# A change to a kernel

A Trainium2 kernel in raw Bass. Each change is traced through the code before it is run; then its result is given, and at the end why.

## The inputs

From the reference program:

~~~python
D_MODEL = 1024
BATCH = 1
SEQ = 256
DEPTH = 2
GRID_W = 64
CTX_LEN = 256
RET_HEADS = 4
RET_DK = 128
RET_DV = 256
RET_CHUNK = 128
RET_GAMMA_EXP0 = 5
NA_HEADS = 8
NA_DH = 64
NA_KH_MAX = 8
NA_KW = 16
FOU_GROUPS = 4
FOU_DG = 128
N_BRANCH = 3
D_FF = 2816
ROPE_BASE = 10000.0
LN_EPS = 1e-6
RET_QK_W = RET_HEADS * RET_DK
RET_V_W = RET_HEADS * RET_DV
NA_W = NA_HEADS * NA_DH
FOU_W = FOU_GROUPS * FOU_DG
SPLIT_SIZES = (RET_QK_W, RET_QK_W, RET_V_W, RET_V_W, NA_W, NA_W, NA_W, FOU_W, N_BRANCH * D_MODEL)
SPLIT_POINTS = tuple(sum(SPLIT_SIZES[:i + 1]) for i in range(len(SPLIT_SIZES) - 1))
D_IN = sum(SPLIT_SIZES)
DEEPNORM_ALPHA = (2 * DEPTH) ** 0.25
DEEPNORM_BETA = (8 * DEPTH) ** -0.25
kernel_name = 'hybrid_retention_natten_fnet_prefix_trunk'
~~~

The reference program's inputs, by name, type and shape:

~~~text
x: float32 [1, 256, 1024]
c: float32 [1, 1024]
ctx: float32 [1, 256, 1024]
c_ctx: float32 [1024]
ada_w: float32 [2, 1024, 9216]
ada_b: float32 [2, 9216]
ln_w: float32 [2, 3, 1024]
ln_b: float32 [2, 3, 1024]
ffa_w1: float32 [2, 1024, 2816]
ffa_w3: float32 [2, 1024, 2816]
ffa_w2: float32 [2, 2816, 1024]
mix_w_in: float32 [2, 1024, 8192]
ret_decay_logit: float32 [2, 2, 4]
ret_gn_w: float32 [2, 1024]
ret_gn_b: float32 [2, 1024]
ret_w_out: float32 [2, 1024, 1024]
na_rpb: float32 [2, 8, 15, 31]
na_w_out: float32 [2, 512, 1024]
fou_w_out: float32 [2, 512, 1024]
mix_w_o: float32 [2, 1024, 1024]
ffb_w1: float32 [2, 1024, 2816]
ffb_w3: float32 [2, 1024, 2816]
ffb_w2: float32 [2, 2816, 1024]
~~~

## The kernel

This version passes the check below. Parts that the changes do not touch are left out, as marked.

~~~python
import itertools
from contextlib import ExitStack
import concourse.bass as bass
from concourse import mybir
F32 = mybir.dt.float32
F32R = mybir.dt.float32r
ALU = mybir.AluOpType
ACT = mybir.ActivationFunctionType
AXX = mybir.AxisListType.X
P = 128
D = 1024
KD = D // P
SEQ = CTX = 256
TOK = SEQ + CTX
NT = TOK // P
LT = SEQ // P
DEPTH = 2
FF = 2816
KF = FF // P
GRID_W = 64
ROWS = SEQ // GRID_W
RH, DK, DV = 4, 128, 256
NH, DH = 8, 64
FG = 4
RPB_R, RPB_C = 15, 31
TAB = 128
# ... lines 27 to 30 left out
RING = 4
TAIL = RING
UN = 1024
SUBS = 3 * DEPTH
AR = 2
HEAD = 7
FFN_ADA = (0,) * HEAD + (2, 2, 2, 2, 0) * 3 + (0,) * HEAD
LAST_ADA = (1,) * KD + (0,) * (KF - KD)
N_FIRST = KD
# ... lines 40 to 44 left out
def ret_steps(l):
    first = [(r, 0, SEQ) for r in (*range(KD), *range(12, 16), *range(8, 12))]
# ... lines 47 to 77 left out
def trunk(nc, io, out):
    AT = plan()
    END = AT["end"]
    ctx = ExitStack()
    with ctx:
        def sem(name):
            return ctx.enter_context(nc.semaphore(name))
        def sb(name, shape, dt=F32, scope=ctx):
            return scope.enter_context(nc.sbuf_tensor(name, shape, dt))
        ps = ctx.enter_context(nc.psum_tensor("ps", [P, 8, 512], F32))
        adaT = sb("adaT", [P, DEPTH, 72])
        modT = sb("modT", [P, 2, 2, KD, 2])
        ident = sb("ident", [P, P])
        swap = sb("swap", [P, P])
        ropeC = sb("ropeC", [P, SEQ])
        ropeS = sb("ropeS", [P, SEQ])
        wmask = sb("wmask", [P, GRID_W])
        mean256 = sb("mean256", [P, P])
        gnw = sb("gnw", [P, DEPTH, KD])
        gnb = sb("gnb", [P, DEPTH, KD])
        lgt = sb("lgt", [P, DEPTH * 2 * RH])
        small = sb("small", [P, 6, DEPTH * 2 * RH])
        c2 = sb("c2", [P, 2, KD])
        st = sb("st", [P, 2, 2, 12])
# ... lines 102 to 107 left out
        c2s = nms[:].rearrange("p (a b) -> p a b", a=2)
        x = sb("x_res", [P, NT, D])
        raw = sb("raw", [P, RING, UN])
        wh = sb("wh", [P, RING, UN], F32R)
        wl = sb("wl", [P, RING, UN], F32R)
        hh = sb("hh", [P, KD, TOK], F32R)
        hl = sb("hl", [P, KD, TOK], F32R)
        araw = sb("araw", [P, AR, D])
# ... lines 116 to 121 stand in the diff
            lnw, lnb = sb("lnw", [P, D], scope=s), sb("lnb", [P, D], scope=s)
            tA, tB = sb("tA", [P, 2, D], scope=s), sb("tB", [P, 2, D], scope=s)
            adarow = tA[0:72, 1, 0:2 * P].rearrange("p (l c) -> p l c", l=DEPTH)
            pad = tA[0:NH * RPB_R, 0, 0:DEPTH * TAB].rearrange("p (l c) -> p l c", l=DEPTH)
        with Scope() as s:
            rv = sb("rv", [P, NT, RH * DV], scope=s)
# ... lines 128 to 166 left out
                ol = sb("ol", [P, KD, TOK], F32R, scope=s)
        tab = nc.dram_tensor("rpb_table", [DEPTH, NH, RPB_R, TAB], F32).ap()
        loaded = [sem(f"loaded{i}") for i in range(RING)]
# ... lines 170 to 176 stand in the diff
        gbias_in, first_mm, ada_mm, mod_taken, gate_ready, mods_ready = [sem(n) for n in ("gbias_in", "first_mm", "ada_mm", "mod_taken", "gate_ready", "mods_ready")]
        y_tile, ln_in, post_stat, post_rstd, x_ready = [sem(n) for n in ("y_tile", "ln_in", "post_stat", "post_rstd", "x_ready")]
        pre_stat, pre_rstd, pre_norm, h_turned, h_mod, h_hi, h_lo = [
            sem(n) for n in ("pre_stat", "pre_rstd", "pre_norm", "h_turned", "h_mod", "h_hi", "h_lo")]
        y_half, h_mod_vec = sem("y_half"), sem("h_mod_vec")
        ff_sig, ff_gate, ff_mul = sem("ff_sig"), sem("ff_gate"), sem("ff_mul")
        stage_hi, stage_lo = sem("stage_hi"), sem("stage_lo")
        in_copied, rv_copied, nv_copied = sem("in_copied"), sem("rv_copied"), sem("nv_copied")
        rg_sig, rg_silu = sem("rg_sig"), sem("rg_silu")
        rope_mm, rope_done = sem("rope_mm"), sem("rope_done")
        dec_arg, dec_exp, dec_ready = sem("dec_arg"), sem("dec_exp"), sem("dec_ready")
        rv_tile, nv_tile, r_score, r_prob, r_out, r_sq, r_raw, r_var, r_vare, r_rstd, r_spread, r_taken, r_fin = [
            sem(n) for n in ("rv_tile", "nv_tile", "r_score", "r_prob", "r_out", "r_sq", "r_raw", "r_var", "r_vare", "r_rstd", "r_spread", "r_taken", "r_fin")]
        f_one, f_onec, f_two, f_hi, f_lo = [sem(n) for n in ("f_one", "f_onec", "f_two", "f_hi", "f_lo")]
        bias_in = [sem(f"bias_in{i}") for i in range(4)]
        bias_masked, nq_zero, nv_zero, nq_copied = [sem(n) for n in ("bias_masked", "nq_zero", "nv_zero", "nq_copied")]
        n_score, n_max, n_exp, n_norm, n_turn, n_turnc, n_out, n_hi, n_lo = [
            sem(n) for n in ("n_score", "n_max", "n_exp", "n_norm", "n_turn", "n_turnc", "n_out", "n_hi", "n_lo")]
        o_hi, o_lo = sem("o_hi"), sem("o_lo")
        g_sig, g_sum = sem("g_sig"), sem("g_sum")
        dve_step, pool_step = sem("dve_step"), sem("pool_step")
        stored = sem("stored")
        def tiles(i):
            return NT if i < SUBS - 2 else LT
        def htiles(i):
            return NT if i < SUBS - 1 else LT
        def post0(i):
            return sum(tiles(j) for j in range(i))
        def pre0(i):
# ... lines 206 to 212 stand in the diff
            return VEC_TILES.index((i, t)) + 1
        def eps_vec(which, i, t):
            return (i >= SUBS - 2 and t < LT) if which == 0 else (i, t) in VEC_TILES
# ... lines 216 to 247 left out
        N_CONST = 9
# ... lines 249 to 274 left out
        ada_ops = list(itertools.accumulate((chunk_streams(s, w) for i in range(-1, SUBS) for s, w in chunks(i) for _ in range(KD)),
# ... lines 276 to 285 left out
        def _(sp):
            def unit(u, src):
                if u >= N_FIRST + RING:
                    sp.wait_ge(w_split, u - RING + 1)
                elif u >= RING:
                    sp.wait_ge(unit_done, u - RING + 1)
                s = u % RING
                k = src.shape[1]
                sp.dma_start(raw[:, s, :].rearrange("p (k n) -> p k n", k=k), src).then_inc(loaded[s], 16)
            def ada_load(i, n):
                s, w = chunks(i)[n // KD]
                kt, m = n % KD, ada0(i) + n
                if m >= AR:
                    sp.wait_ge(ada_step, ada_ops[m - AR + 1])
                sp.dma_start(araw[:, m % AR, :], io["ada_w"][s // 3, kt * P:(kt + 1) * P, bass.ds((s % 3 * 3 + w) * D, D)])\
                  .then_inc(ada_loaded[m % AR], 16)
            def gate_bias(i):
                if i:
                    sp.wait_ge(gate_ready, gate_halves(i))
                c = (i % 3 * 3 + 2) * D
# ... lines 306 to 316 stand in the diff
                    sp.wait_ge(g_sum, 5 + 40 * (i // 3 + 1))
                elif i >= 1:
                    sp.wait_ge(x_ready, post0(i))
                sp.dma_start(lnw[:], io["ln_w"][i // 3, i % 3].partition_broadcast(P)).then_inc(ln_in, 16)
                sp.dma_start(lnb[:], io["ln_b"][i // 3, i % 3].partition_broadcast(P)).then_inc(ln_in, 16)
            def ffn(i):
# ... lines 323 to 329 stand in the diff
                for q, (p, lo, hi) in enumerate(ffn_steps(i)):
                    unit(u + 2 * q, rows(w1, p * P, P))
                    upto = min(n_ada, sum(pace[:max(q - 4, 0)]) + AR)
                    for n in range(issued, upto):
# ... lines 334 to 339 stand in the diff
                for q in range(KF * (2 if both(i) else 1)):
                    k0 = q % KF
                    unit(u + q, w2[k0 * P:(k0 + 1) * P, :].rearrange("(k p) n -> p k n", p=P))
            def mixer(l):
                i = 3 * l + 1
                win = io["mix_w_in"][l]
# ... lines 346 to 366 left out
                for h in range(4, NH):
                    sp.wait_ge(n_max, n0[l] + len(n_items[l]) // 4 * (h // 2 - 2) + 3 + h % 2)
# ... lines 369 to 388 left out
            sp.wait_ge(x_ready, post0(SUBS - 1) + 1)
            sp.dma_start(out[0, 0:P, :], x[:, 0, :]).then_inc(stored, 16)
            for h in range(2):
                sp.wait_ge(x_ready, post0(SUBS - 1) + 2 + h)
                sp.dma_start(out[0, P:2 * P, h * 512:(h + 1) * 512], x[:, 1, h * 512:(h + 1) * 512]).then_inc(stored, 16)
            sp.wait_ge(stored, 16 * 3)
        @block.scalar
        def _(act):
            A = nc.scalar
            def rounded(u):
                if u >= END:
                    return
                s = u % RING
                act.wait_ge(loaded[s], 16 * (u // RING + 1))
                act.wait_ge(unit_done, u - RING + 1)
                A.activation(wh[:, s, :], raw[:, s, :], ACT.Copy).then_inc(w_rounded, 1)
            def normalise(i, t):
                act.wait_ge(pre_rstd, pre0(i) + t + 1)
                if t >= LT:
                    act.wait_ge(h_lo, pre0(i) + t - LT + 1)
                A.activation(tB[:, t % 2], x[:, t], ACT.Identity, scale=mv[:, 1, t, 2:3],
# ... lines 410 to 415 stand in the diff
                s = t // LT
                for k in range(KD):
                    ins = A.activation(tB[:, t % 2, k * P:(k + 1) * P], y[:, k], ACT.Identity, scale=modT[:, i % 2, 1, k, s:s + 1],
                                       bias=modT[:, i % 2, 0, k, s:s + 1])
                ins.then_inc(h_mod, 1)
                act.wait_ge(h_mod, act_modulated(i, t))
                high(i, t)
            def high(i, t):
                if (i, t) in VEC_TILES:
                    act.wait_ge(h_mod_vec, vec_modulated(i, t))
                A.activation(hh[:, :, t * P:(t + 1) * P], tB[:, t % 2].rearrange("p (k n) -> p k n", k=KD),
                             ACT.Copy).then_inc(h_hi, 1)
            def stage(i, u, src, n, q):
                sh_ = (stage_m if i % 3 == 1 else stage_f)[0]
                half, k0 = divmod(q, n)
                if q >= TAIL:
                    act.wait_ge(unit_done, u + q - TAIL + 1)
# ... lines 433 to 436 left out
                A.activation(sh_[:, q % TAIL], src[:, k0, half * SEQ:(half + 1) * SEQ], ACT.Copy).then_inc(stage_hi, 1)
            def down(i, u, src, n):
                for q in range(TAIL, n * (2 if both(i) else 1)):
                    rounded(u + q)
                    stage(i, u, src, n, q)
                    if n == KF and both(i):
# ... lines 443 to 448 left out
                        if q == n + 16:
                            modulate(i + 1, 1)
            def begin(i, u):
                if i and i % 3 != 2 and both(i - 1):
                    for j in range(RING):
                        rounded(u + j)
# ... lines 455 to 463 stand in the diff
                        normalise(i, 0)
                    for j in range(n):
                        rounded(u + j)
                    if not both(i - 1):
                        normalise(i, 0)
                    modulate(i, 0)
                    high(i, 1)
                    for j in range(n, RING):
                        rounded(u + j)
                    return
                modulate(i, 0)
                modulate(i, 1)
            def ffn(i):
                u, m = AT["w13", i], ff0(i)
# ... lines 478 to 490 stand in the diff
                    rounded(v + 4)
# ... lines 492 to 501 stand in the diff
                if RH * l + h >= 1:
                    act.wait_ge(dec_ready, RH * l + h)
                A.activation(dec[:, h % 2, 0:2], dec[:, h % 2, 0:2], ACT.Exp)
                A.activation(dec2[:], dist[:, 2], ACT.Exp, scale=small[:, 5, f:f + 1])
                A.activation(dec[:, h % 2, 2:4], dist[:, 3], ACT.Exp, scale=small[:, 5, b:b + 1]).then_inc(dec_exp, 1)
            def retention(l):
# ... lines 508 to 511 left out
                for t, (h, s) in enumerate(items):
# ... lines 513 to 518 left out
                    A.activation(rq2[:, t % 2], y, ACT.Square).then_inc(r_sq, 1)
                    A.copy(kq[:, h::4, s * SEQ:(s + 1) * SEQ], y).then_inc(r_raw, 1)
            def attention(l, N):
                items, b = n_items[l], n0[l]
                per = len(items) // NH
                for t in range(len(items) + 5):
                    if 3 <= t < len(items) + 3:
# ... lines 526 to 531 left out
                        A.copy(o[:, :, ::-1] if items[v][1] == 0 else o, y).then_inc(n_turnc, 1)
# ... lines 533 to 552 left out
            def mixer(l):
# ... lines 554 to 603 left out
                for t in range(NT):
                    act.wait_ge(*((nv_tile, (NT - 1) * l + t + 1) if t < NT - 1 else (unit_done, u + 4)))
# ... lines 606 to 611 left out
                def gate(v, mm, w):
                    act.wait_ge(unit_done, v + 2 * w + 1)
                    act.wait_ge(g_sum, 40 * l + 5 * mm + 2 * w + 1)
                    A.activation(sg[:, w, 0:N], ps[:, (0 if mm else 7, 2, 5)[w], 0:N], ACT.Sigmoid).then_inc(g_sig, 1)
                for mm in range(KD):
# ... lines 617 to 623 left out
                    rounded(v + 8)
                    if mm == KD - 1:
                        act.wait_ge(unit_done, v + 4)
                        for q in range(TAIL):
                            stage(i, AT["wo", l], rgz, KD, q)
                    gate(v, mm, 2)
# ... lines 630 to 661 stand in the diff
                mixer(l)
                begin(3 * l + 2, AT["w13", 3 * l + 2])
                ffn(3 * l + 2)
                if 3 * l + 3 < SUBS:
                    begin(3 * l + 3, AT["w13", 3 * l + 3])
        @block.gpsimd
        def _(pool):
            G = nc.gpsimd
            steps = [0]
            def link(ins):
                steps[0] += 1
                ins.then_inc(pool_step, 1)
                pool.wait_ge(pool_step, steps[0])
            def rstd(which, i, t, done):
# ... lines 676 to 684 left out
                G.tensor_scalar(m[:, 3:4], m[:, 3:4], -1.0, None, ALU.mult).then_inc(done, 1)
# ... lines 686 to 721 left out
        def _(dve):
            V = nc.vector
            steps = [0]
            def link(ins):
                steps[0] += 1
                ins.then_inc(dve_step, 1)
                dve.wait_ge(dve_step, steps[0])
            def f(ap):
                return ap.bitcast(F32)
            def split(u):
                if u >= END:
                    return
                dve.wait_ge(w_rounded, u + 1)
                s = u % RING
                V.tensor_tensor(wl[:, s, :], raw[:, s, :], f(wh[:, s, :]), ALU.subtract).then_inc(w_split, 1)
            def ada(i, n):
                s, w = chunks(i)[n // KD]
                kt, m = n % KD, ada0(i) + n
                dve.wait_ge(ada_loaded[m % AR], 16 * (m // AR + 1))
                for st in range(chunk_streams(s, w)):
                    c = c2[:, st, kt:kt + 1]
                    if kt == 0:
                        if m:
                            dve.wait_ge(ada_mm, ada_sums(i) + (0, gate_halves(i + 1) - gate_halves(i), gate_halves(i + 1) - gate_halves(i) + mod_sums(i))[n // KD])
                        ins = V.tensor_scalar(acc[:, st], araw[:, m % AR], c, None, ALU.mult)
                    else:
                        dve.wait_ge(ada_step, ada_ops[m - 1] + st + 1)
                        ins = V.scalar_tensor_tensor(out=acc[:, st], in0=araw[:, m % AR], scalar=c, in1=acc[:, st], op0=ALU.mult, op1=ALU.add)
                    ins.then_inc(ada_step, 1)
# ... lines 751 to 757 left out
            def take_mods(s, w, bank, scale):
                ns = htiles(s) // LT
                c = s % 3 * 3 * KD + w * KD
                y = ps[:, bank, w * 2 * KD:(w + 1) * 2 * KD].rearrange("p (k s) -> p k s", k=KD)
                b = adaT[:, s // 3, c:c + KD].unsqueeze(2).broadcast_to([P, KD, ns])
                V.scalar_tensor_tensor(out=modT[:, s % 2, w, :, 0:ns], in0=y[:, :, 0:ns], scalar=scale, in1=b, op0=ALU.mult,
                                       op1=ALU.add).then_inc(mods_ready, 1)
# ... lines 765 to 790 left out
            def stats(src, which, i, t, done):
                for k in range(2):
                    ins = V.bn_stats(st[:, which, t % 2, 6 * k:6 * k + 6], src[:, k * 512:(k + 1) * 512])
                link(ins)
                moments(which, i, t, done)
# ... lines 796 to 816 left out
            def normalise(i, t):
                dve.wait_ge(pre_rstd, pre0(i) + t + 1)
                dve.wait_ge(pre_norm, pre0(i) + t)
                V.tensor_scalar(tB[:, t % 2], x[:, t], mv[:, 1, t, 0:1], mv[:, 1, t, 2:3], ALU.subtract, ALU.mult).then_inc(pre_norm, 1)
            def modulate(i, t):
                dve.wait_ge(mods_ready, 2 * (i + 1))
                dve.wait_ge(h_turned, pre0(i) + t + 1)
                b = h_bank(i, t)
                y = ps[:, b:b + 2].rearrange("p a n -> p (a n)").rearrange("p (k n) -> p k n", k=KD)
                s = t // LT
                for k in range(KD):
                    ins = V.tensor_scalar(tB[:, t % 2, k * P:(k + 1) * P], y[:, k], modT[:, i % 2, 1, k, s:s + 1],
                                          modT[:, i % 2, 0, k, s:s + 1], ALU.mult, ALU.add)
                ins.then_inc(h_mod_vec, 1)
            def residual(i, t):
# ... lines 832 to 836 left out
                else:
                    dve.wait_ge(unit_done, u + n * (1 + t // LT))
# ... lines 839 to 843 left out
            def front(i, t):
# ... lines 845 to 848 left out
                for h in range(n):
                    w = slice(h * D // n, (h + 1) * D // n)
                    V.scalar_tensor_tensor(out=x[:, t, w], in0=a[:, w], scalar=mv[:, 0, t, 2:3], in1=lnb[:, w], op0=ALU.mult,
                                           op1=ALU.add).then_inc(x_ready, 1)
                if i < SUBS and t < htiles(i):
                    dve.wait_ge(x_ready, post0(i - 1) + t + 1)
                    stats(x[:, t], 1, i, t, pre_stat)
            def rest(i, t):
                dve.wait_ge(h_hi, pre0(i) + t + 1)
                V.tensor_tensor(hl[:, :, t * P:(t + 1) * P], tB[:, t % 2].rearrange("p (k n) -> p k n", k=KD),
# ... lines 859 to 869 stand in the diff
                dve.wait_ge(adab_copied, 1)
                for l in range(DEPTH):
# ... lines 872 to 885 stand in the diff
                    for j in range(RING):
                        split(u + j)
                    return
# ... lines 889 to 910 left out
            def down(i, u, src, n):
                for q in range(TAIL, n * (2 if both(i) else 1)):
# ... lines 913 to 916 left out
                    if both(i):
# ... lines 918 to 928 left out
                        if k0 == 18:
                            rest(i + 1, 1)
            def ffn(i):
                u, m = AT["w13", i], ff0(i)
                B, steps = in_banks(i), ffn_steps(i)
                n_ada, n = KD * len(chunks(i)), 0
                pace, gate_step = (FFN_ADA, 12) if i + 1 < SUBS else (LAST_ADA, 9)
# ... lines 936 to 948 stand in the diff
                    if q >= len(steps) - TAIL:
                        stage(i, g, KF, q - (len(steps) - TAIL))
# ... lines 951 to 957 stand in the diff
                    dve.wait_ge(unit_done, v + 2)
                    V.tensor_tensor(g[:, p, lo:hi], sgb, ps[:, B[2 * j + 1], lo:hi], ALU.mult).then_inc(ff_mul, 1)
                    if q == gate_step:
# ... lines 961 to 964 left out
                        turned_mods(i, (q - 17) // 5)
                    for _ in range(pace[q]):
                        ada(i, n)
# ... lines 968 to 973 stand in the diff
                V.tensor_tensor(rq2[:, j % 2, 0], ps[:, bank, 0:SEQ], ropeS[:], ALU.mult)
                link(V.tensor_tensor(t, t, ropeC[:], ALU.mult))
                V.tensor_tensor(t, t, rq2[:, j % 2, 0], ALU.add).then_inc(rope_done, 1)
            def dec_first(l, h):
# ... lines 978 to 980 left out
                V.scalar_tensor_tensor(out=d, in0=dist[:, 1], scalar=small[:, 5, bb:bb + 1], in1=d, op0=ALU.mult,
                                       op1=ALU.add).then_inc(dec_arg, 1)
# ... lines 983 to 986 left out
            def retention(l):
                items, b = r_items[l], r0[l]
                per = len(items) // RH
                def probs(t):
                    h, s = items[t]
                    if t % per == 0:
                        dve.wait_ge(dec_exp, RH * l + h + 1)
                        V.tensor_tensor(dec[:, h % 2, 2:4], dec[:, h % 2, 2:4], dec2[:], ALU.add).then_inc(dec_ready, 1)
# ... lines 995 to 1000 left out
                    V.scalar_tensor_tensor(out=rp[:, t % 2, 0:n], in0=y, scalar=float(DK ** -0.5), in1=dec[:, h % 2, 0:n],
                                           op0=ALU.mult, op1=ALU.mult).then_inc(r_prob, 1)
                def variance(t):
                    dve.wait_ge(r_var, b + t + 1)
                    V.tensor_scalar(rve[:, t % 4], ps[:, 6, 0:LT], EPS, None, ALU.add).then_inc(r_vare, 1)
# ... lines 1006 to 1074 left out
            def mixer(l):
# ... lines 1076 to 1078 left out
                for n, slot in enumerate(ret_slots(l)):
# ... lines 1080 to 1095 left out
                    dst = rgz[:, r, lo:hi] if r < KD else kq[:, r - KD, lo:hi]
# ... lines 1097 to 1147 left out
                for mm in range(KD):
                    v, q = u + 5 * mm, 5 + 40 * l + 5 * mm
                    z = rgz[:, mm, 0:N]
                    def gated(w, out, bank, uu):
                        dve.wait_ge(g_sig, 3 + 24 * l + 3 * mm + w + 1)
                        dve.wait_ge(unit_done, v + uu)
                        V.tensor_tensor(out, sg[:, w, 0:N], ps[:, bank, 0:N], ALU.mult).then_inc(g_sum, 1)
# ... lines 1155 to 1159 left out
                    for n, (w, bank) in enumerate(((1, 3), (2, 4))):
# ... lines 1161 to 1167 left out
                        V.tensor_tensor(z, z, sg[:, w, 0:N], ALU.add).then_inc(g_sum, 1)
# ... lines 1169 to 1175 left out
                    for n in range(MERGE_PACE[l][mm]):
                        ada(i, MERGE_ADA + sum(MERGE_PACE[l][:mm]) + n)
                down(i, AT["wo", l], rgz, KD)
            dve.sem_inc(ff_mul, 2)
            dve.sem_inc(in_copied, 4)
# ... lines 1181 to 1203 stand in the diff
                mixer(l)
                begin(3 * l + 2, AT["w13", 3 * l + 2])
                ffn(3 * l + 2)
                begin(3 * l + 3, AT["w13", 3 * l + 3] if 3 * l + 3 < SUBS else END)
        @block.tensor
        def _(pe):
            T = nc.tensor
# ... lines 1211 to 1216 left out
            def form_a(u, bank, src, n, kts=KD, row=0, last=True, n0=0, src_at={}):
# ... lines 1218 to 1220 left out
                for kt in range(kts):
                    if kt in src_at:
                        pe.wait_ge(*src_at[kt])
                    c = (row + kt) * P
                    ins = three(ps[:, bank, n0:n], (wh[:, s, c:c + P], wl[:, s, c:c + P]),
                                (src[0][:, kt, n0:n], src[1][:, kt, n0:n]), kt == 0, kt == kts - 1)
                if last:
                    ins.then_inc(unit_done, 1)
# ... lines 1229 to 1238 stand in the diff
                    T.matmul(ps[:, banks[h], :], mean256[:], acc[:, st, h * 512:(h + 1) * 512], start=True, stop=True).then_inc(ada_mm, 1)
            def ada_mods(i, w, bank):
                pe.wait_ge(ada_step, ada_ops[ada0(i) + (w + (2 if i >= 0 else 1)) * KD])
                for k in range(KD):
                    for st in range(htiles(i + 1) // LT):
                        c = 2 * (w * KD + k) + st
                        ins = T.matmul(ps[:, bank, c:c + 1], acc[:, st, k * P:(k + 1) * P], mean256[:, 0:1], start=True, stop=True)
                ins.then_inc(ada_mm, 1)
            def ada_turns(i, w):
                pe.wait_ge(ada_step, ada_ops[ada0(i) + (w + 2) * KD])
# ... lines 1249 to 1251 left out
                ins.then_inc(ada_mm, 1)
            def mixer_turn(i, w, st):
                pe.wait_ge(ada_step, ada_ops[ada0(i) + (w + 2) * KD])
# ... lines 1255 to 1260 left out
                ins.then_inc(ada_mm, 1)
            def turn(i, t):
                b = h_bank(i, t)
                pe.wait_ge(pre_norm, pre0(i) + t + 1)
                for k in range(KD):
                    ins = T.transpose(ps[:, b + k // 4, (k % 4) * P:(k % 4 + 1) * P], tB[:, t % 2, k * P:(k + 1) * P], ident[:])
                ins.then_inc(h_turned, 1)
            def down(i, u, n):
# ... lines 1269 to 1283 left out
                for q in range(total - TAIL):
# ... lines 1285 to 1301 left out
                    ins.then_inc(unit_done, 1)
                t0 = LT if both(i) else 0
                for t in range(t0, t0 + LT):
                    if t > t0 and not both(i):
                        for h in range(2):
                            for q in range(total - TAIL, total):
                                ins = product(q, t, last=q == total - 1, hs=(h,))
                                if h:
                                    ins.then_inc(unit_done, 1)
# ... lines 1311 to 1313 left out
                    for q in range(total - TAIL, total):
# ... lines 1315 to 1317 left out
                        if t > t0:
                            ins.then_inc(unit_done, 1)
                        elif q == total - 1:
                            ins.then_inc(y_tile, 1)
            def ffn(i):
# ... lines 1323 to 1325 left out
                if i % 3 == 2:
                    turn(i, 0)
                    turn(i, 1)
                pe.wait_ge(h_lo, pre0(i) + LT)
                for q, (p, lo, hi) in enumerate(ffn_steps(i)):
                    v, j = u + 2 * q, q % 2
                    if hi == TOK and lo == 0:
                        pe.wait_ge(h_lo, pre0(i + 1))
                    pe.wait_ge(ff_mul, m + q + 1)
                    form_a(v, B[2 * j], src, hi, n0=lo)
                    if htiles(i) == NT and q in ((1, 2) if i == 0 else (3, 5)):
                        turn(i, q + 1 if i == 0 else 2 + q // 4)
                    if q == gate_step:
                        for st in range(streams(i)):
                            b0 = free_bank(i, st)
                            ada_gates(i, st, (b0, b0 + 1))
                    if i + 1 < SUBS and q == 17:
                        pe.wait_ge(gate_ready, gate_halves(i + 1))
                        ada_turns(i, 0)
                    if i + 1 < SUBS and q == 22:
                        pe.wait_ge(mods_ready, 2 * i + 3)
# ... lines 1347 to 1349 left out
                if i + 1 < SUBS:
                    pe.wait_ge(mods_ready, 2 * (i + 2))
                down(i, AT["w2", i], KF)
            def token_form(u, n, width_, tile_done, order, banks_free, between={}):
                kt_per = UN // width_
                def product(k, t):
                    s = (u + k) % RING
                    for kk in range(kt_per):
                        kt = k * kt_per + kk
# ... lines 1359 to 1364 left out
                for k in range(n - TAIL):
# ... lines 1366 to 1370 left out
                    ins.then_inc(unit_done, 1)
# ... lines 1372 to 1487 left out
            def mixer(l):
# ... lines 1489 to 1561 left out
                pe.wait_ge(nv_copied, NT * (l + 1))
# ... lines 1563 to 1565 left out
                for mm in range(KD):
# ... lines 1567 to 1582 left out
                    form_a(v + 4, 5, src, N)
                    if mm == 3 and htiles(i + 1) == NT:
                        mixer_turn(i, 0, 1)
                pe.wait_ge(g_sig, 24 * l + 3 * (KD - 1) + 5)
# ... lines 1587 to 1606 stand in the diff
                ffn(3 * l + 2)
def constants():
    import numpy as np
    f32 = np.float32
    k = {"k_ident": np.eye(P, dtype=f32)}
    swap = np.zeros((P, P), f32)
# ... lines 1613 to 1616 left out
    for half, p in enumerate((pos // GRID_W, pos % GRID_W)):
        ang = p.astype(f32)[None, :] * freq[:, None]
        for a in range(2):
            rows = slice(half * 2 * q + a * q, half * 2 * q + (a + 1) * q)
# ... lines 1621 to 1647 left out
def kernel(**inputs):
# ... lines 1649 to 1652 left out
    arrays, io = {}, {}
    both = [("na_fou_w_out", np.concatenate([inputs["na_w_out"], inputs["fou_w_out"]], axis=1))]
    for name, a in [(n, inputs[n]) for n in _INS] + both + list(constants().items()):
        a = np.ascontiguousarray(a)
        arrays[f"in_{name}"] = a
        io[name] = nc.dram_tensor(f"in_{name}", a.shape, mybir.dt.from_np(a.dtype), kind="ExternalInput").ap()
# ... lines 1659 to 1662 left out
~~~

## The check

Each version is built for the chip and then run in the instruction-level simulator with its race detector on. The run must end, and the outputs must be finite and agree with the reference within bounds. A version can fail by a data race, a semaphore race, a deadlock, NaN or inf, wrong values, a read of memory that it has not written, or a refusal by the build. The simulator fills memory that was never written with NaN and refuses most reads of bytes that still belong to an earlier tile.

## Change 1, to the kernel above

~~~diff
--- before.py
+++ after.py
@@ -116,6 +116,7 @@
         acc = sb("acc", [P, 2, D])
         gateB = sb("gateB", [P, 2, D])
         gbias = sb("gbias", [P, D])
+        crow = gbias[0:KD, 0:2 * P].rearrange("k (a p) -> k a p", a=2)
         class Scope(ExitStack):
             tag = ""
         with Scope() as s:
@@ -170,7 +171,8 @@
         w_rounded, w_split, unit_done = sem("w_rounded"), sem("w_split"), sem("unit_done")
         c_in, ident_in, const_in, pad_zero, pad_in, tab_in, dist_in, dft_in, adab_in = [
             sem(n) for n in ("c_in", "ident_in", "const_in", "pad_zero", "pad_in", "tab_in", "dist_in", "dft_in", "adab_in")]
-        x_in, tables_set, c_sig, c_silu = [sem(n) for n in ("x_in", "tables_set", "c_sig", "c_silu")]
+        x_in, ctx_in, tables_set, c_turned, c_sig, c_silu = [sem(n) for n in ("x_in", "ctx_in", "tables_set", "c_turned", "c_sig", "c_silu")]
+        scale_copied, shift_turned, shift_taken, shift_ctx = [sem(n) for n in ("scale_copied", "shift_turned", "shift_taken", "shift_ctx")]
         lg_abs, lg_exp, lg_ready = sem("lg_abs"), sem("lg_exp"), sem("lg_ready")
         ada_loaded = [sem(f"ada_loaded{i}") for i in range(AR)]
         ada_step, adab_turned, adab_copied, adab_ready = [sem(n) for n in ("ada_step", "adab_turned", "adab_copied", "adab_ready")]
@@ -206,7 +208,7 @@
             return sum(htiles(j) for j in range(i))
         def both(i):
             return tiles(i) == NT
-        VEC_TILES = [(2, 1), (5, 1)]
+        VEC_TILES = [(0, 1), (2, 1), (5, 1)]
         def act_modulated(i, t):
             return sum((j, k) not in VEC_TILES for j in range(i + 1) for k in range(htiles(j)) if (j, k) <= (i, t))
         def vec_modulated(i, t):
@@ -306,11 +308,11 @@
                 sp.dma_start(gbias[:], io["ada_b"][i // 3, c:c + D].partition_broadcast(P)).then_inc(gbias_in, 16)
             def rows(w, c0, n, k0=0, k1=KD):
                 return w[k0 * P:k1 * P, bass.ds(c0, n)].rearrange("(k p) n -> p k n", p=P)
-            sp.dma_start(c2[:, 0, :], io["c"].rearrange("a (k p) -> p (a k)", p=P), allow_slow_non_contiguous=True).then_inc(c_in, 16)
-            sp.dma_start(c2[:, 1, :], io["c_ctx"].rearrange("(k p) -> p k", p=P), allow_slow_non_contiguous=True).then_inc(c_in, 16)
+            sp.dma_start(crow[:, 0], io["c"].rearrange("a (k p) -> (a k) p", p=P)).then_inc(c_in, 16)
+            sp.dma_start(crow[:, 1], io["c_ctx"].rearrange("(k p) -> k p", p=P)).then_inc(c_in, 16)
             for u in range(N_FIRST):
                 ada_load(-1, u)
-                unit(u, rows(io["ada_w"][0], D + u * P, P))
+                unit(u, io["ada_w"][0, u * P:(u + 1) * P, D:2 * D].rearrange("(k p) n -> p k n", p=P))
             def ln_params(i):
                 if i % 3 == 1:
                     sp.wait_ge(unit_done, AT["wo", i // 3])
@@ -323,7 +325,6 @@
                 l, w = i // 3, "ffa" if i % 3 == 0 else "ffb"
                 w1, w3, w2 = io[w + "_w1"][l], io[w + "_w3"][l], io[w + "_w2"][l]
                 u = AT["w13", i]
-                gate_bias(i)
                 n_ada = KD * len(chunks(i))
                 issued = 0
                 pace = FFN_ADA if i + 1 < SUBS else LAST_ADA
@@ -334,6 +335,11 @@
                         ada_load(i, n)
                     issued = upto
                     unit(u + 2 * q + 1, rows(w3, p * P, P))
+                    if i == 0 and q == 2:
+                        for t in range(LT):
+                            sp.dma_start(x[:, LT + t, :], io["ctx"][0, t * P:(t + 1) * P, :]).then_inc(ctx_in, 16)
+                    if q == 4:
+                        gate_bias(i)
                 assert issued == n_ada
                 ln_params(i)
                 u = AT["w2", i]
@@ -410,6 +416,8 @@
                              bias=mv[:, 1, t, 3:4]).then_inc(pre_norm, 1)
             def modulate(i, t):
                 act.wait_ge(mods_ready, 2 * (i + 1))
+                if i == 0 and t == LT:
+                    act.wait_ge(shift_ctx, 1)
                 act.wait_ge(h_turned, pre0(i) + t + 1)
                 b = h_bank(i, t)
                 y = ps[:, b:b + 2].rearrange("p a n -> p (a n)").rearrange("p (k n) -> p k n", k=KD)
@@ -455,9 +463,14 @@
                     return
                 if i == 0:
                     normalise(i, 0)
-                    normalise(i, 1)
-                    for j in range(RING):
+                    act.wait_ge(unit_done, N_FIRST)
+                    A.copy(gateB[0:2, 0], ps[0:2, 0:2].rearrange("p a n -> p (a n)")).then_inc(scale_copied, 1)
+                    rounded(u)
+                    modulate(i, 0)
+                    high(i, 1)
+                    for j in range(1, RING):
                         rounded(u + j)
+                    return
                 else:
                     n = 2 if both(i - 1) else RING
                     if both(i - 1):
@@ -478,13 +491,7 @@
                 B, steps = in_banks(i), ffn_steps(i)
                 for q, (p, lo, hi) in enumerate(steps):
                     v, j = u + 2 * q, q % 2
-                    if i == 0:
-                        if q == 0:
-                            normalise(i, 2)
-                            normalise(i, 3)
-                        if q in (1, 2):
-                            modulate(i, q + 1)
-                    elif htiles(i) == NT and q in (3, 5):
+                    if htiles(i) == NT and q in (3, 5):
                         normalise(i, 2 + q // 4)
                     if q >= len(steps) - TAIL:
                         stage(i, AT["w2", i], g, KF, q - (len(steps) - TAIL))
@@ -492,10 +499,31 @@
                     act.wait_ge(unit_done, v + 1)
                     act.wait_ge(ff_mul, m + q + 1)
                     A.activation(sgf[:, j, lo:hi], ps[:, B[2 * j], lo:hi], ACT.Sigmoid).then_inc(ff_sig, 1)
-                    if i and htiles(i) == NT and q in (3, 5):
+                    if htiles(i) == NT and q in (3, 5):
                         modulate(i, 2 + q // 4)
+                    if i == 0:
+                        tables(q)
                     rounded(v + 5)
                 down(i, AT["w2", i], g, KF)
+            def tables(q):
+                if HEAD <= q < HEAD + 4:
+                    dst, name = ((swap, "k_swap"), (ropeC, "k_rope_c"), (ropeS, "k_rope_s"), (wmask, "k_wmask"))[q - HEAD]
+                    act.dma_start(dst[:], io[name]).then_inc(const_in, 16)
+                elif HEAD + 4 <= q < HEAD + 4 + DEPTH:
+                    l = q - HEAD - 4
+                    act.dma_start(gnw[:, l, :], io["ret_gn_w"][l].rearrange("(k p) -> p k", p=P), allow_slow_non_contiguous=True).then_inc(const_in, 16)
+                    act.dma_start(gnb[:, l, :], io["ret_gn_b"][l].rearrange("(k p) -> p k", p=P), allow_slow_non_contiguous=True).then_inc(const_in, 16)
+                elif q == HEAD + 4 + DEPTH:
+                    act.dma_start(lgt[:], io["ret_decay_logit"].rearrange("l d h -> (l d h)").partition_broadcast(P)).then_inc(const_in, 16)
+                    act.wait_ge(pad_in, 16 * DEPTH)
+                    for l in range(DEPTH):
+                        act.dma_start(tab[l].rearrange("h r c -> (h r) c"), pad[:, l, :]).then_inc(tab_in, 16)
+                elif q == HEAD + 7 + DEPTH:
+                    act.wait_ge(tab_in, 16 * DEPTH)
+                    act.wait_ge(const_in, 16 * N_CONST)
+                    A.activation(small[:, 0], lgt[:], ACT.Abs).then_inc(lg_abs, 1)
+                    act.wait_ge(lg_abs, 1)
+                    A.activation(small[:, 1], small[:, 0], ACT.Exp, scale=-1.0).then_inc(lg_exp, 1)
             def decay(l, h):
                 f, b = 2 * l * RH + h, (2 * l + 1) * RH + h
                 act.wait_ge(dec_arg, RH * l + h + 1)
@@ -630,32 +658,17 @@
                 down(i, AT["wo", l], rgz, KD)
             act.sem_inc(g_sig, 3)
             act.sem_inc(w_rounded, N_FIRST)
+            act.dma_start(ident[:], io["k_ident"]).then_inc(ident_in, 16)
             for t in range(LT):
                 act.dma_start(x[:, t, :], io["x"][0, t * P:(t + 1) * P, :]).then_inc(x_in, 16)
-                act.dma_start(x[:, LT + t, :], io["ctx"][0, t * P:(t + 1) * P, :]).then_inc(x_in, 16)
-            act.wait_ge(c_in, 32)
-            A.activation(c2s, c2[:], ACT.Sigmoid).then_inc(c_sig, 1)
-            act.dma_start(ident[:], io["k_ident"]).then_inc(ident_in, 16)
+            act.wait_ge(c_turned, 2)
+            A.activation(c2s, ps[:, 5, 0:2 * KD].rearrange("p (a k) -> p a k", a=2), ACT.Sigmoid).then_inc(c_sig, 1)
             for l in range(DEPTH):
                 act.dma_start(adarow[:, l, :], io["ada_b"][l].rearrange("(r c) -> r c", c=P)).then_inc(adab_in, 16)
             act.wait_ge(pad_zero, 1)
             for l in range(DEPTH):
                 act.dma_start(pad[:, l, 48:48 + RPB_C], io["na_rpb"][l].rearrange("h r c -> (h r) c")).then_inc(pad_in, 16)
             begin(0, N_FIRST)
-            for dst, name in ((swap, "k_swap"), (ropeC, "k_rope_c"), (ropeS, "k_rope_s"), (wmask, "k_wmask")):
-                act.dma_start(dst[:], io[name]).then_inc(const_in, 16)
-            for l in range(DEPTH):
-                act.dma_start(gnw[:, l, :], io["ret_gn_w"][l].rearrange("(k p) -> p k", p=P), allow_slow_non_contiguous=True).then_inc(const_in, 16)
-                act.dma_start(gnb[:, l, :], io["ret_gn_b"][l].rearrange("(k p) -> p k", p=P), allow_slow_non_contiguous=True).then_inc(const_in, 16)
-            act.dma_start(lgt[:], io["ret_decay_logit"].rearrange("l d h -> (l d h)").partition_broadcast(P)).then_inc(const_in, 16)
-            act.wait_ge(pad_in, 16 * DEPTH)
-            for l in range(DEPTH):
-                act.dma_start(tab[l].rearrange("h r c -> (h r) c"), pad[:, l, :]).then_inc(tab_in, 16)
-            act.wait_ge(tab_in, 16 * DEPTH)
-            act.wait_ge(const_in, 16 * N_CONST)
-            A.activation(small[:, 0], lgt[:], ACT.Abs).then_inc(lg_abs, 1)
-            act.wait_ge(lg_abs, 1)
-            A.activation(small[:, 1], small[:, 0], ACT.Exp, scale=-1.0).then_inc(lg_exp, 1)
             for l in range(DEPTH):
                 ffn(3 * l)
                 begin(3 * l + 1, AT["ret_in", l])
@@ -859,11 +872,12 @@
                                 f(hh[:, :, t * P:(t + 1) * P]), ALU.subtract).then_inc(h_lo, 1)
             def first_norm():
                 ada(-1, 0)
-                dve.wait_ge(x_in, 16 * NT)
-                for t in range(NT):
+                for t in range(LT):
+                    dve.wait_ge(x_in, 16 * LT)
                     stats(x[:, t], 1, 0, t, pre_stat)
                     ada(-1, 1 + t)
-                for n in range(1 + NT, KD):
+                normalise(0, 1)
+                for n in range(1 + LT, KD - 1):
                     ada(-1, n)
                 dve.wait_ge(adab_turned, DEPTH)
                 V.tensor_copy(adaT[:].rearrange("p l r -> p (l r)"), ps[:, 6, 0:DEPTH * 72]).then_inc(adab_copied, 1)
@@ -872,14 +886,25 @@
                     b = adaT[:, l].rearrange("p (s w k) -> p s w k", w=3, k=KD)[:, :, 1, :]
                     ins = V.tensor_scalar(b, b, 1.0, None, ALU.add)
                 link(ins)
-                dve.wait_ge(unit_done, N_FIRST)
-                take_mods(0, 1, 7, 1.0)
-                dve.wait_ge(ada_mm, 1)
-                take_mods(0, 0, 1, float(DV))
-                for j in range(RING):
-                    split(N_FIRST + j)
+                ada(-1, KD - 1)
+                first_shift(0)
+                dve.wait_ge(first_mm, 1)
+                take_mods(0, 1, 0, 1.0)
+                modulate(0, 1)
+                split(N_FIRST)
                 for t in range(LT):
                     rest(0, t)
+                for j in range(1, RING):
+                    split(N_FIRST + j)
+                first_shift(1)
+            def first_shift(st):
+                dve.wait_ge(shift_turned, st + 1)
+                y = ps[:, 6:8].rearrange("p a n -> p (a n)").rearrange("p (k n) -> p k n", k=KD)
+                m = modT[:, 0, 0, :, st]
+                ins = V.tensor_reduce(m, y, AXX, ALU.add)
+                ins.then_inc(shift_taken, 1)
+                dve.wait_ge(shift_taken, st + 1)
+                V.tensor_tensor(m, m, adaT[:, 0, 0:KD], ALU.add).then_inc(shift_ctx if st else mods_ready, 1)
             def begin(i, u):
                 if both(i - 1) and i % 3 != 2:
                     residual(i, 2)
@@ -936,13 +961,15 @@
                 for q, (p, lo, hi) in enumerate(steps):
                     v, j = u + 2 * q, q % 2
                     sgb = sgf[:, j, lo:hi]
-                    if i == 0:
-                        if q in (4, 5):
-                            rest(i, q - 2)
-                    elif htiles(i) == NT:
-                        if q == 0:
+                    if i == 0 and q == HEAD + 8 + DEPTH:
+                        decay_logs()
+                    if htiles(i) == NT:
+                        if i == 0 and q in (1, 2):
+                            dve.wait_ge(ctx_in, 16 * LT)
+                            stats(x[:, 1 + q], 1, 0, 1 + q, pre_stat)
+                        if i and q == 0:
                             residual(i, 3)
-                        if q in (1, 3):
+                        if i and q in (1, 3):
                             front(i, 2 + q // 2)
                         if q == 4:
                             rest(i, 2)
@@ -951,7 +978,7 @@
                     split(v + 4)
                     dve.wait_ge(ff_sig, m + q + 1)
                     V.tensor_tensor(sgb, sgb, ps[:, B[2 * j], lo:hi], ALU.mult).then_inc(ff_gate, 1)
-                    if i and htiles(i) == NT and q == 6:
+                    if htiles(i) == NT and q == 6:
                         rest(i, 3)
                     split(v + 5)
                     dve.wait_ge(ff_gate, m + q + 1)
@@ -968,6 +995,21 @@
                         n += 1
                 assert n == n_ada
                 down(i, AT["w2", i], g, KF)
+            def decay_logs():
+                dve.wait_ge(lg_exp, 1)
+                link(V.tensor_scalar(small[:, 2], small[:, 1], 2.0, None, ALU.add))
+                link(V.reciprocal(small[:, 3], small[:, 2]))
+                link(V.tensor_tensor(small[:, 2], small[:, 1], small[:, 3], ALU.mult))
+                link(V.tensor_tensor(small[:, 3], small[:, 2], small[:, 2], ALU.mult))
+                link(V.tensor_scalar(small[:, 4], small[:, 3], 1.0 / 15, None, ALU.mult))
+                for c in (13, 11, 9, 7, 5, 3):
+                    link(V.scalar_tensor_tensor(out=small[:, 4], in0=small[:, 4], scalar=1.0 / c, in1=small[:, 3],
+                                                op0=ALU.add, op1=ALU.mult))
+                link(V.tensor_scalar(small[:, 4], small[:, 4], 1.0, -2.0, ALU.add, ALU.mult))
+                link(V.tensor_tensor(small[:, 4], small[:, 4], small[:, 2], ALU.mult))
+                V.scalar_tensor_tensor(out=small[:, 5], in0=lgt[:], scalar=0.0, in1=small[:, 4], op0=ALU.min,
+                                       op1=ALU.add).then_inc(lg_ready, 1)
+                dve.wait_ge(lg_ready, 1)
             def rope(l, j, k, bank):
                 t = kq[:, k, 0:SEQ]
                 dve.wait_ge(rope_mm, 8 * l + j + 1)
@@ -1181,23 +1223,9 @@
             dve.sem_inc(g_sum, 5)
             dve.sem_inc(w_split, N_FIRST)
             dve.wait_ge(c_sig, 1)
-            V.tensor_tensor(c2[:], c2[:], c2s, ALU.mult).then_inc(c_silu, 1)
+            V.tensor_tensor(c2[:], ps[:, 5, 0:2 * KD].rearrange("p (a k) -> p a k", a=2), c2s, ALU.mult).then_inc(c_silu, 1)
             dve.wait_ge(c_silu, 1)
             first_norm()
-            dve.wait_ge(lg_exp, 1)
-            link(V.tensor_scalar(small[:, 2], small[:, 1], 2.0, None, ALU.add))
-            link(V.reciprocal(small[:, 3], small[:, 2]))
-            link(V.tensor_tensor(small[:, 2], small[:, 1], small[:, 3], ALU.mult))
-            link(V.tensor_tensor(small[:, 3], small[:, 2], small[:, 2], ALU.mult))
-            link(V.tensor_scalar(small[:, 4], small[:, 3], 1.0 / 15, None, ALU.mult))
-            for c in (13, 11, 9, 7, 5, 3):
-                link(V.scalar_tensor_tensor(out=small[:, 4], in0=small[:, 4], scalar=1.0 / c, in1=small[:, 3],
-                                            op0=ALU.add, op1=ALU.mult))
-            link(V.tensor_scalar(small[:, 4], small[:, 4], 1.0, -2.0, ALU.add, ALU.mult))
-            link(V.tensor_tensor(small[:, 4], small[:, 4], small[:, 2], ALU.mult))
-            V.scalar_tensor_tensor(out=small[:, 5], in0=lgt[:], scalar=0.0, in1=small[:, 4], op0=ALU.min,
-                                   op1=ALU.add).then_inc(lg_ready, 1)
-            dve.wait_ge(lg_ready, 1)
             for l in range(DEPTH):
                 ffn(3 * l)
                 begin(3 * l + 1, AT["ret_in", l])
@@ -1229,10 +1257,16 @@
             def first(u):
                 s = u % RING
                 pe.wait_ge(loaded[s], 16 * (u // RING + 1))
-                c = 2 * (KD + u)
-                for kt in range(KD):
-                    ins = T.matmul(ps[:, 7, c:c + 2], raw[:, s, kt * P:(kt + 1) * P], c2[:, :, kt], start=kt == 0, stop=kt == KD - 1)
+                for h in range(2):
+                    ins = T.matmul(ps[0:2, h, :], c2[:, :, u], raw[:, s, h * 512:(h + 1) * 512], start=u == 0, stop=u == KD - 1)
                 ins.then_inc(unit_done, 1)
+            def shift_turn(st):
+                pe.wait_ge(ada_step, ada_ops[KD - 1] + st + 1)
+                if st:
+                    pe.wait_ge(shift_taken, st)
+                for k in range(KD):
+                    ins = T.transpose(ps[:, 6 + k // 4, (k % 4) * P:(k % 4 + 1) * P], acc[:, st, k * P:(k + 1) * P], ident[:])
+                ins.then_inc(shift_turned, 1)
             def ada_gates(i, st, banks):
                 pe.wait_ge(ada_step, ada_ops[ada0(i) + KD])
                 for h in range(2):
@@ -1587,20 +1621,29 @@
                 pe.wait_ge(g_sum, 40 * l + 5 * (KD - 1) + 7)
                 mixer_turn(i, 1, 0)
                 down(i, AT["wo", l], KD)
+            pe.wait_ge(ident_in, 16)
+            pe.wait_ge(c_in, 32)
+            for a in range(2):
+                T.transpose(ps[:, 5, a * KD:(a + 1) * KD], crow[:, a], ident[0:KD, 0:KD]).then_inc(c_turned, 1)
             pe.wait_ge(c_silu, 1)
-            for u in range(RING):
+            for u in range(N_FIRST):
                 first(u)
-            pe.wait_ge(ident_in, 16)
-            pe.wait_ge(adab_in, 16 * DEPTH)
-            for l in range(DEPTH):
-                T.transpose(ps[:, 6, l * 72:(l + 1) * 72], adarow[:, l, :], ident[0:72, 0:72]).then_inc(adab_turned, 1)
-            for u in range(RING, N_FIRST):
-                first(u)
-            turn(0, 0)
-            turn(0, 1)
-            ada_mods(-1, 0, 1)
+                if u == RING - 1:
+                    pe.wait_ge(adab_in, 16 * DEPTH)
+                    for l in range(DEPTH):
+                        T.transpose(ps[:, 6, l * 72:(l + 1) * 72], adarow[:, l, :], ident[0:72, 0:72]).then_inc(adab_turned, 1)
+                if u in (5, 6):
+                    turn(0, u - 5)
+            pe.wait_ge(adab_copied, 1)
+            shift_turn(0)
+            pe.wait_ge(scale_copied, 1)
+            for k in range(KD):
+                c = 2 * (KD + k)
+                ins = T.transpose(ps[:, 0, c:c + 2], gateB[0:2, 0, k * P:(k + 1) * P], ident[0:2, 0:2])
+            ins.then_inc(first_mm, 1)
+            shift_turn(1)
+            pe.sem_inc(ada_mm, 1)
             pe.wait_ge(mods_ready, 2)
-            pe.wait_ge(adab_copied, 1)
             for l in range(DEPTH):
                 ffn(3 * l)
                 mixer(l)
~~~

### Trace

1. The hunks in order.
 - `crow` is a view of `gbias[0:8, 0:256]`.
 - New semaphores: `ctx_in`, `c_turned`, `scale_copied`, `shift_turned`, `shift_taken`, `shift_ctx`.
 - `VEC_TILES` gains (0, 1).
 - SP loads c into `crow`, and the first eight units become row blocks of `ada_w`. `gate_bias(i)` moves to q == 4, and the ctx rows of `x` load at q == 2 of ffn(0).
 - ACT `modulate` adds a `shift_ctx` wait. `begin(0)` is rewritten with a copy from banks 0 and 1 to `gateB`. ACT `ffn` moves normalise/modulate of tiles 2 and 3 from q = 0, 1, 2 to q = 3 and 5. `tables(q)` takes over the constant loads, and the ACT prologue is reordered.
 - DVE `first_norm` is rewritten with `first_shift` (banks 6, 7). DVE `ffn` takes stats of tiles 2, 3 at q = 1, 2 and `rest` at q = 4, 6. `decay_logs` moves to q = 17.
 - PE `first` now writes banks 0 and 1, `shift_turn` is added, and the PE prologue is rewritten. PE `ffn` has no hunk.

2. Does the gate bias overwrite `crow` before PE reads it? At q = 4 of ffn(0) SP has passed `unit(17)`, which waits `w_split` >= 14. Eight of those counts come from `dve.sem_inc(w_split, N_FIRST)` and the rest from splits after `dve.wait_ge(c_sig, 1)`. `c_sig` follows `act.wait_ge(c_turned, 2)`, and both transposes of `crow` increment `c_turned`. Closed by that wait.

3. Bank 5 in the prologue: PE transposes write columns 0 to 15, ACT Sigmoid waits `c_turned` 2, DVE multiplies after `c_sig`, and PE goes on after `c_silu`. No two engines meet there. `c2` is written by DVE before `first` reads it, under `c_silu`.

4. `first(u)` keeps one group open in bank 0 and one in bank 1 over eight units, with `start=u == 0`. By the Trainium skill's PSUM page a first matmul clears its own bank and quadrants, so a write elsewhere does no harm. Do `turn(0, 0)` and `turn(0, 1)`, issued at u = 5 and 6, land in banks 0 or 1? `h_bank` is left out. In the passing version the turned tiles sat beside bank 7 (`first`), bank 6 (bias turns) and bank 1 (`ada_mods(-1, 0, 1)`), so two disjoint neighbouring pairs fit only in 2, 3 and 4, 5. No clash is shown.

5. The prologue order. DVE `normalise(0, 1)` waits `pre_rstd` 2 and `pre_norm` 1; ACT `normalise(0, 0)` waits only `pre_rstd` 1. PE passes both turns and finishes `first(7)`, so `unit_done` is 8. ACT copies banks 0, 1 into `gateB` and raises `scale_copied`. PE does `shift_turn(0)` after `adab_copied`, then writes bank 0 columns 16 to 31 and raises `first_mm`. DVE: `first_shift(0)` raises `mods_ready` to 1, then `take_mods(0, 1, 0, 1.0)` reads those columns (w = 1 gives 16:32) and raises it to 2. `shift_turn(1)` needs `shift_taken` 1, raised by the first reduce. No cycle. `acc` is overwritten by ada(0, 0) only after DVE's own `first_shift(1)` saw `shift_turned` 2, so the early `pe.sem_inc(ada_mm, 1)` does no harm.

6. DVE then runs `modulate(0, 1)`, `split(8)`, `rest(0, 0)`, `rest(0, 1)`. ACT does `rounded(8)`, `modulate(0, 0)`, and `high` twice, the second waiting `h_mod_vec` 1. All satisfied, `h_lo` reaches 2, and splits 9 to 11 follow.

7. The ctx load. SP at q = 2 issues unit 12 (`w_split` >= 9) and unit 13 (`w_split` >= 10); `first_norm` leaves `w_split` at 12. The two DMAs start, and DVE at q = 1 waits `ctx_in` 32. That wait closes without help from PE's ffn steps.

8. Tiles 2 and 3 through ffn(0). Who turns them, and when? PE `ffn` still reads `if htiles(i) == NT and q in ((1, 2) if i == 0 else (3, 5)):` with `turn(i, q + 1 if i == 0 else 2 + q // 4)`. So for i = 0 PE runs `turn(0, 2)` inside q = 1, and `turn` opens with `pe.wait_ge(pre_norm, pre0(i) + t + 1)`, that is `pre_norm` >= 3.

9. `pre_norm` stands at 2 after the prologue: one from ACT `normalise(0, 0)`, one from DVE `normalise(0, 1)`. The third comes from ACT `normalise(0, 2)`. The removed lines did it at q == 0; the new line is `if htiles(i) == NT and q in (3, 5): normalise(i, 2 + q // 4)`, so tile 2 (2 + 3 // 4 = 2) waits for ACT's q = 3. DVE's steps at q = 1, 2 are stats only and raise `pre_stat`.

10. Can ACT reach q = 3 while PE stands in q = 1? u = 8. At q = 2, v = 12 and ACT waits `act.wait_ge(unit_done, v + 1)` = 13 before its Sigmoid. Unit 12 is PE's `form_a(v, ...)` of q = 2, issued after the q = 1 turn in PE's program. While PE waits at `turn(0, 2)`, `unit_done` is at most 12 even if the left-out lines put unit 11 before the turn. By printed order unit 11 comes later, so ACT stops still earlier, at `rounded(v + 5)` = `rounded(15)` of q = 1, which waits `unit_done` 12. Either way ACT never arrives at q = 3.

11. Is there any other increment to release it? `pre_norm` for later sub-layers comes only after ffn(0). The added prologue `sem_inc` raises `ada_mm` only, and no printed `sem_inc` touches `pre_norm`. PE waits for ACT's q = 3, and ACT waits for PE's q = 2: a closed cycle on every schedule.

12. Remaining places, briefly. `pad` and `adarow` lie in `tA`. The table stores at q = 13 still read `pad`, and the printed code shows no use of `tA` by then. `decay_logs` at q = 17 waits `lg_exp`, issued by ACT at q = 16. These lie beyond the stopped point. `shift_ctx` is raised before ffn(0), and its wait would pass.

13. The prologue shows no race or unwritten read, and its counts close. The first thing met is the mismatch between PE's turn at q = 1, 2 and ACT's normalise moved to q = 3, 5 for i = 0. The forecast is a hang in the first feed-forward, independent of timing.

Verdict before the run: it deadlocks (chance of passing: 3 in 100).

### Result

The version deadlocked.

~~~text
DeadlockException: Deadlock detected!
simulate(): machine quiescent with 54 timeline(s) still parked — deadlock:
  core 0 I-10185: parked on SemWait { wait: SyncWait { sync_type: semaphore, id: 148, ant_name: Some("pre_norm"), wait_mode: sem_ge_imm, wait_value: Some(3), wait_reg: None }, receive_overhead_ns: 29 }
  core 0 I-10203
~~~

## Trying a fix

Steps 8 to 10 found this: I-10185, parked on `pre_norm` at 3, fits `turn(0, 2)` on PE. The message is cut at I-10203. A repair can move PE's turns to steps 3 and 5, keeping the ACT and DVE schedule the change introduced.

~~~diff
--- before.py
+++ after.py
@@ -1368,6 +1368,6 @@
                     pe.wait_ge(ff_mul, m + q + 1)
                     form_a(v, B[2 * j], src, hi, n0=lo)
-                    if htiles(i) == NT and q in ((1, 2) if i == 0 else (3, 5)):
-                        turn(i, q + 1 if i == 0 else 2 + q // 4)
+                    if htiles(i) == NT and q in (3, 5):
+                        turn(i, 2 + q // 4)
                     if q == gate_step:
                         for st in range(streams(i)):
~~~

ACT normalises tiles 2 and 3 at steps 3 and 5 before its wait on PE, so `pre_norm` can reach 3 and 4 for the turns in those steps. DVE's rests at 4 and 6 follow. The main risks are the left-out `h_bank`, the Pool order behind `pre_rstd`, and a hidden fault in the deferred tables or the new shift sums. Sub-layer 3 already uses this pattern, so passing is more likely than not. Chance of passing: 77 in 100.

The patched version passed the check.

The pass bears out the cause in the simulator; the patched version was not run on a chip. The patch cures the fault: PE's turns of tiles 2 and 3 now stand in the steps where ACT normalises them. It gives up no part of the change and adds no wait. The forecast's worries about `h_bank` and the Pool order concerned left-out lines; no fault showed there. The printed code shows no other place to mend.

## Why change 1 failed

The rule comes from the code: a semaphore wait must not precede, in its engine's program, work that its increment depends on. In the kernel before the change, `normalise(i, 2)` at q == 0 protected PE's line. A chip would hang as well: the Trainium skill's page on debugging hangs lists an unsatisfiable set of semaphore waits as a cause.

The trace in hindsight. The verdict before the run was right. Steps 8 to 10 decided it. One sentence of step 11 is false: `pre_norm` for later sub-layers does not come only after ffn(0), since ACT's `down`, which `ffn` calls, runs `modulate(i + 1, 1)`, and that needs tile 1 of sub-layer 1 normalised and turned. The conclusion stands, because `down` follows the steps where ACT and PE stop. Step 4 rested on the left-out `h_bank`, inferring banks 2 to 5 from neighbouring uses. Step 10 allowed for left-out lines around unit 11 and reached the same deadlock either way. The pass of the patched version, which differs from the failing one only in the PE turn lines, settles the prologue doubts of steps 2 to 7 and step 12 for the simulator; nothing there is settled for a chip. The trace named no second fault.

To carry over. When a change moves a producer to a later loop step on one engine, find every other engine's wait on its semaphore and check that no work the producer needs comes after that wait in the waiting engine's program, whether in a later step or in the same one. Look especially at special cases such as `if i == 0` that are left unchanged on one engine.
